# A change to a kernel

A Trainium2 kernel in Tile for eight cores. Each change is traced through the code before it is run; then its result is given, and at the end why.

## The inputs

From the reference program:

~~~python
D_MODEL = 2048
BATCH = 1
SEQ = 256
DEPTH = 2
HEAD_DIM = 128
N_HEADS = D_MODEL // HEAD_DIM
MIX_WIDTH = N_HEADS * HEAD_DIM
N_SB_HEADS = N_HEADS // 2
N_FOX_HEADS = N_HEADS - N_SB_HEADS
SB_WIDTH = N_SB_HEADS * HEAD_DIM
FOX_WIDTH = N_FOX_HEADS * HEAD_DIM
P_IN = 3 * SB_WIDTH + 4 * FOX_WIDTH + N_FOX_HEADS
D_FF = (11 * D_MODEL) // 4
N_EXPERTS = 8
TOP_K = 2
D_FF_EXPERT = D_MODEL // 2
BLOCK_Q = 128
N_QUERY_CHUNKS = 8
NORM_EPS = 1e-6
kernel_name = "hybrid_stickbreak_fox_moe_trunk"
_drawn_inputs = setup_float32
def setup_float32(seed: int = 0) -> dict:
    key = jax.random.key(0)
    ks = jax.random.split(key, 20)
    n_dense = (DEPTH + 1) // 2
    n_moe = DEPTH // 2
    nrm = jax.random.normal
    f32 = jnp.float32
    def gain(k, shape):
        return 1.0 + 0.02 * nrm(k, shape, f32)
    return {
        "x": nrm(ks[0], (BATCH, SEQ, D_MODEL), f32),
        "attn_norm": gain(ks[1], (DEPTH, D_MODEL)),
        "w_in": nrm(ks[2], (DEPTH, D_MODEL, P_IN), f32) * D_MODEL ** -0.5,
        "b_forget": 0.1 * nrm(ks[3], (DEPTH, N_FOX_HEADS), f32),
        "fox_q_norm": gain(ks[4], (DEPTH, HEAD_DIM)),
        "fox_k_norm": gain(ks[5], (DEPTH, HEAD_DIM)),
        "sb_out_norm": gain(ks[6], (DEPTH, SB_WIDTH)),
        "fox_out_norm": gain(ks[7], (DEPTH, FOX_WIDTH)),
        "w_out": nrm(ks[8], (DEPTH, MIX_WIDTH, D_MODEL), f32) * MIX_WIDTH ** -0.5,
        "ffn_norm": gain(ks[9], (DEPTH, D_MODEL)),
        "dense_w_gate": nrm(ks[10], (n_dense, D_MODEL, D_FF), f32) * D_MODEL ** -0.5,
        "dense_w_up": nrm(ks[11], (n_dense, D_MODEL, D_FF), f32) * D_MODEL ** -0.5,
        "dense_w_down": nrm(ks[12], (n_dense, D_FF, D_MODEL), f32) * D_FF ** -0.5,
        "router_w": nrm(ks[13], (n_moe, D_MODEL, N_EXPERTS), f32) * D_MODEL ** -0.5,
        "moe_w_gate": nrm(ks[14], (n_moe, N_EXPERTS, D_MODEL, D_FF_EXPERT), f32) * D_MODEL ** -0.5,
        "moe_w_up": nrm(ks[15], (n_moe, N_EXPERTS, D_MODEL, D_FF_EXPERT), f32) * D_MODEL ** -0.5,
        "moe_w_down": nrm(ks[16], (n_moe, N_EXPERTS, D_FF_EXPERT, D_MODEL), f32) * D_FF_EXPERT ** -0.5,
        "final_norm": gain(ks[17], (D_MODEL,)),
    }
def setup_float32(seed=0):
    import zlib
    import numpy as np
    out = dict(_drawn_inputs(seed))
    spreads = {}
    factors = {'fox_q_norm': 7.249, 'fox_k_norm': 4.584, 'fox_out_norm': 2.913, 'final_norm': 2.826}
    for name, (base, spread) in spreads.items():
        noise = np.random.default_rng([zlib.crc32(name.encode()), seed]).standard_normal(out[name].shape)
        drawn = base * np.exp(spread * noise) if base else spread * noise
        out[name] = __import__('jax').numpy.asarray(drawn.astype(out[name].dtype))
    for name, factor in factors.items():
        out[name] = (out[name] * factor).astype(out[name].dtype)
    return out
def setup_inputs():
    return {k: jnp.asarray(v).astype(jnp.bfloat16) for k, v in setup_float32(0).items()}
~~~

## The kernel

This version passes the check below.

~~~python
import concourse.tile as tile
import concourse.bass as bass
from concourse import mybir
BF = mybir.dt.bfloat16
HF = mybir.dt.float16
F32 = mybir.dt.float32
ALU = mybir.AluOpType
ACT = mybir.ActivationFunctionType
AX = mybir.AxisListType
A8 = ("core_a", "core_b", "hbm")
GROUPS = [list(range(8))]
P = 128
EPS = 1e-6
SCALE = 128 ** -0.5
NEG = -30000.0
NX = 11
CAP = 64
def input_shard_spec():
    return {
        "attn_norm": (None, A8),
        "ffn_norm": (None, A8),
        "final_norm": (A8,),
        "sb_out_norm": (None, A8),
        "fox_out_norm": (None, A8),
        "b_forget": (None, A8),
        "w_out": (None, None, A8),
        "dense_w_gate": (None, None, A8),
        "dense_w_up": (None, None, A8),
        "dense_w_down": (None, A8, None),
        "router_w": (None, A8, None),
        "moe_w_gate": (None, A8, None, None),
        "moe_w_up": (None, A8, None, None),
        "moe_w_down": (None, A8, None, None),
    }
def kernel(tc, ins, outs):
    nc = tc.nc
    out = outs[0]
    pid = nc.sync.partition_id()
    pidv = nc.vector.partition_id()
    pidp = nc.tensor.partition_id()
    slot_to = [(8 + j - pidv) % 8 for j in range(7)]
    slot_of = [y + (pidv + (y + 1)) // 8 for y in range(7)]
    from contextlib import ExitStack
    with ExitStack() as st:
        wp = st.enter_context(tc.sbuf_pool(name="wp", bufs=1))
        cp = st.enter_context(tc.sbuf_pool(name="cp", bufs=1))
        ap_ = st.enter_context(tc.sbuf_pool(name="ap", bufs=2))
        mp = st.enter_context(tc.psum_pool(name="mp", bufs=1))
        xn = cp.tile([P, 2, 256], BF, name="xn")
        gr0 = cp.tile([4, P], BF, name="gr0")
        gr = cp.tile([14, P], BF, name="gr")
        wf = cp.tile([P, 3, 2, 8], BF, name="wf")
        bfr = cp.tile([1, 2], BF, name="bfr")
        with nc.allow_non_contiguous_dma(reason="small"):
            nc.sync.dma_start(out=xn[:], in_=ins["x"][0, :, bass.ds(pid * 256, 256)].rearrange("(b p) c -> p b c", p=P))
            nc.scalar.dma_start(out=gr0[:], in_=ins["attn_norm"].rearrange("l (j p) -> (l j) p", p=P))
            for l in range(2):
                nc.sync.dma_start(out=wf[:, l], in_=ins["w_in"][l, bass.ds(pid * 256, 256), 7168:7176].rearrange("(j p) e -> p j e", p=P))
        nc.scalar.preload_act_table_set("natural_log_exp_and_others")
        def late_loads():
            with nc.allow_non_contiguous_dma(reason="small"):
                nc.sync.dma_start(out=gr[0:4, :], in_=ins["ffn_norm"].rearrange("l (j p) -> (l j) p", p=P))
                nc.sync.dma_start(out=gr[4:6, :], in_=ins["final_norm"].rearrange("(j p) -> j p", p=P))
                nc.sync.dma_start(out=gr[6:8, :], in_=ins["sb_out_norm"][:, :])
                nc.sync.dma_start(out=gr[8:10, :], in_=ins["fox_out_norm"][:, :])
                nc.sync.dma_start(out=gr[10:12, :], in_=ins["fox_q_norm"][:, :])
                nc.sync.dma_start(out=gr[12:14, :], in_=ins["fox_k_norm"][:, :])
                nc.sync.dma_start(out=wf[:, 2], in_=ins["router_w"][0].rearrange("(j p) e -> p j e", p=P))
                nc.sync.dma_start(out=bfr[:], in_=ins["b_forget"].rearrange("l o -> o l"))
        hist = []
        clock = [4.0]
        w_at = {}
        def wdma(key, cost, o, i):
            d = nc.sync.dma_start(out=o, in_=i)
            clock[0] += cost
            w_at.setdefault(key, []).append(clock[0])
            if len(hist) >= 2:
                tc.add_manual_dep(d.ins, hist[-2].ins.name, mybir.DependencyInfo(mybir.DependencyClass.Sync, mybir.DependencyReason.DATA), reason="throttle")
            hist.append(d)
        win = {}
        wout = {}
        def load_attn(l, tag):
            w = wp.tile([P, 16, 896], BF, name=f"win{l}", tag=tag)
            win[l] = w
            src = ins["w_in"][l].rearrange("(t p) c -> p t c", p=P)
            for k in range(8):
                if l == 0 and k == 2:
                    late_loads()
                wdma(f"in{l}", 1.5, w[:, 2 * k:2 * k + 2, :], src[:, 2 * k:2 * k + 2, bass.ds(pid * 896, 896)])
            wo = wp.tile([P, 8, 2, 256], BF, name=f"wout{l}", tag=f"wout{l}")
            wout[l] = wo
            for j in range(2):
                wdma(f"out{l}", 1.9, wo[:, :, j, :], ins["w_out"][l, j * 1024:(j + 1) * 1024, :].rearrange("(r p) c -> p r c", p=P))
        def split(key, o, i, n):
            step = 16 // n
            for k in range(n):
                wdma(key, 2.88e6 / n / 290e3, o[:, k * step:(k + 1) * step], i[:, k * step:(k + 1) * step])
        load_attn(0, "a")
        wg0 = wp.tile([P, 16, 704], BF, name="wg0", tag="c")
        split("dg", wg0[:], ins["dense_w_gate"][0].rearrange("(t p) c -> p t c", p=P), 8)
        wu0 = wp.tile([P, 16, 704], BF, name="wu0", tag="d")
        split("du", wu0[:], ins["dense_w_up"][0].rearrange("(t p) c -> p t c", p=P), 8)
        wd0 = wp.tile([P, 6, 2048], BF, name="wd0", tag="e")
        for t in range(5):
            wdma("dd", 1.8, wd0[:, t], ins["dense_w_down"][0, t * P:(t + 1) * P, :])
        wdma("dd", 0.9, wd0[0:64, 5], ins["dense_w_down"][0, 640:704, :])
        load_attn(1, "f")
        ua = wp.tile([P, 7, 2, 1024], BF, name="ua", tag="a")
        ub = wp.tile([P, 2, 2, 1024], BF, name="ub", tag="wout0")
        uc = wp.tile([P, 5, 2, 1024], BF, name="uc", tag="c")
        ud = wp.tile([P, 5, 2, 1024], BF, name="ud", tag="d")
        ue = wp.tile([P, 6, 2048], BF, name="ue", tag="e")
        gsrc = ins["moe_w_gate"][0, 0].rearrange("(u t p) c -> p u t c", p=P, t=2)
        usrc = ins["moe_w_up"][0, 0].rearrange("(u t p) c -> p u t c", p=P, t=2)
        gu_ = [ua[:, k] for k in range(7)] + [ub[:, 0]]
        uu_ = [uc[:, k] for k in range(5)] + [ud[:, k] for k in range(3)]
        du_ = [ud[:, 3 + k].rearrange("p t c -> p (t c)") for k in range(2)] + [ue[:, k] for k in range(6)]
        for k in range(8):
            wdma("mg", 1.8, gu_[k], gsrc[:, k])
        for q in range(2):
            for k in range(8):
                wdma(f"mu{q}", 0.9, uu_[k][:, :, q * 512:(q + 1) * 512], usrc[:, k, :, q * 512:(q + 1) * 512])
        for k in range(8):
            wdma("md", 1.8, du_[k], ins["moe_w_down"][0, 0, k * P:(k + 1) * P, :])
        g = nc.gpsimd
        ident = cp.tile([P, P], F32, name="ident")
        g.memset(ident[:], 0.0)
        g.affine_select(out=ident[:], in_=ident[:], compare_op=ALU.not_equal, fill=1.0, base=0, pattern=[[-1, P]], channel_multiplier=1)
        identb = cp.tile([P, P], BF, name="identb")
        nc.vector.tensor_copy(identb[:], ident[:])
        identh = cp.tile([P, P], HF, name="identh")
        nc.vector.tensor_copy(identh[:], ident[:])
        ones = cp.tile([P, P], F32, name="ones")
        nc.vector.memset(ones[:], 1.0)
        nones = cp.tile([P, P], HF, name="nones")
        nc.vector.memset(nones[:], -1.0)
        onesb = cp.tile([P, P], BF, name="onesb")
        nc.vector.memset(onesb[:], 1.0)
        ntri = cp.tile([P, P], HF, name="ntri")
        g.affine_select(out=ntri[:], in_=nones[:], compare_op=ALU.is_ge, fill=0.0, base=0, pattern=[[-1, P]], channel_multiplier=1)
        onesh = cp.tile([P, P], HF, name="onesh")
        nc.vector.memset(onesh[:], 1.0)
        triu = cp.tile([P, P], HF, name="triu")
        g.affine_select(out=triu[:], in_=onesh[:], compare_op=ALU.is_ge, fill=0.0, base=0, pattern=[[1, P]], channel_multiplier=-1)
        epsd = cp.tile([P, P], F32, name="epsd")
        nc.vector.tensor_scalar_mul(epsd[:], ident[:], 128 * EPS)
        zb = cp.tile([P, P], BF, name="zb")
        nc.vector.memset(zb[:], 0.0)
        nms = cp.tile([P, P], BF, name="nms")
        g.affine_select(out=nms[:], in_=zb[:], compare_op=ALU.is_gt, fill=NEG, base=0, pattern=[[1, P]], channel_multiplier=-1)
        nmf = cp.tile([P, P], BF, name="nmf")
        g.affine_select(out=nmf[:], in_=zb[:], compare_op=ALU.is_ge, fill=NEG, base=0, pattern=[[-1, P]], channel_multiplier=1)
        hids = [cp.tile([P, 8, P], HF, name=f"hid{b}") for b in range(2)]
        for b in range(2):
            g.memset(hids[b][64:128, 5, :], 0.0)
        g.memset(wd0[64:128, 5], 0.0)
        epst = cp.tile([P, 1], F32, name="epst")
        nc.vector.memset(epst[:], EPS)
        def ps(b, tag="mm", dt=F32):
            return mp.tile([P, 512 if dt == F32 else 1024], dt, name=f"ps_{tag}{b}", tag=f"{tag}{b}", bufs=2 if tag == "mm" else 1)
        def sb(shape, dt, name, tag=None, bufs=1):
            return ap_.tile(list(shape), dt, name=name, tag=tag or name, bufs=bufs)
        def w1(name, b, n=256):
            return sb([P, n], F32, f"{name}{b}", "w1", 10)
        def h5(name, b, dt=HF, n=256):
            return sb([P, n], dt, f"{name}{b}", "h5", 14)
        def big(name, b, shape, dt):
            return sb(shape, dt, f"{name}{b}", f"big{b}", 1)
        gn = cp.tile([P, 18], F32, name="gn")
        gqs = cp.tile([P, 2], F32, name="gqs")
        wfg = cp.tile([P, 3, 2, 8], F32, name="wfg")
        bff = cp.tile([1, 2], F32, name="bff")
        bfo = cp.tile([P, 2], F32, name="bfo")
        def fold(i):
            for j in range(2):
                gi = (0, 2, 6)[i] + j
                nc.vector.tensor_scalar_mul(wfg[:, i, j, :], wf[:, i, j, :], gn[:, gi:gi + 1])
        def early_prep():
            gps = ps(0, "sm", BF)
            nc.tensor.transpose(gps[:, 0:4], gr0[:], identb[0:4, 0:4])
            nc.vector.tensor_copy(gn[:, 0:4], gps[:, 0:4])
        def late_prep():
            gps = ps(0, "sm", BF)
            nc.tensor.transpose(gps[:, 0:14], gr[:], identb[0:14, 0:14])
            nc.vector.tensor_copy(gn[:, 4:18], gps[:, 0:14])
            nc.vector.tensor_scalar_mul(gqs[:], gn[:, 14:16], SCALE)
            fold(1)
            fold(2)
            nc.vector.tensor_copy(bff[:], bfr[:])
            bps = ps(1, "sm")
            nc.tensor.matmul(bps[:, 0:2], ones[0:1, :], bff[:], start=True, stop=True)
            nc.vector.tensor_copy(bfo[:], bps[:, 0:2])
        msgs = [cp.tile([P, 140], F32, name=f"msg{b}") for b in range(2)]
        for b in range(2):
            nc.vector.memset(msgs[b][:, 128:140], 0.0)
        iota1 = cp.tile([P, P], F32, name="iota1")
        g.iota(iota1[:], pattern=[[1, P]], base=1, channel_multiplier=0, allow_small_or_imprecise_dtypes=True)
        hfin = [cp.tile([P, 2, P], F32, name=f"hfin{b}") for b in range(2)]
        hres = [cp.tile([P, 2, P], F32, name=f"hres{b}") for b in range(2)]
        flat = lambda t: t.rearrange("p j t -> p (j t)")
        def rsqrt(o, i, scale):
            nc.scalar.activation(o, i, ACT.Ln, bias=epst[:], scale=scale)
            nc.scalar.activation(o, o, ACT.Exp, scale=-0.5)
        MM = 0.066
        AGT = 3.2
        rbuf = [[cp.tile([P, 8, 140], F32, name=f"rb{b}{k}") for k in range(2)] for b in range(2)]
        cc = st.enter_context(tc.collective(replica_groups=GROUPS, shared_outs=[r[:] for rr in rbuf for r in rr], sems=NX * 2))
        turn = [0, 0]
        def exchange(b, mine, n, dt, **kw):
            k = turn[b]
            turn[b] += 1
            full = rbuf[b][k % 2]
            view = full[:].rearrange("p r f -> p (r f)")
            view = (view if dt == F32 else view.bitcast(HF))[:, 0:8 * n].rearrange("p (r f) -> p r f", r=8)
            sem = cc.sems[b * NX + k]
            i = cc.remote_dma_broadcast_einops(view, mine, remote_sem=sem, **kw)
            cc.wait_inc(sem, i, acquire=[view])
            return view
        def allgather(b, mine, n, nm):
            return exchange(b, mine, n, mine.dtype, repeat="R p f -> S p R f")
        def row_stats(b, h, wi):
            sq = w1("sq", b)
            nc.scalar.activation(sq[:], flat(h[:]), ACT.Square)
            sps = ps(b, "sm")
            nm = 1
            if wi is not None:
                nm = 9
                for j in range(2):
                    nc.tensor.matmul(sps[:, 1:9], h[:, j, :], wfg[:, wi, j, :], start=(j == 0), stop=(j == 1))
            for j in range(2):
                nc.tensor.matmul(sps[:, 0:1], sq[:, j * P:(j + 1) * P], ones[:, 0:1], start=(j == 0), stop=(j == 1))
            return sps, nm
        def send_norm(b, gi, wi):
            m = msgs[b]
            msg = m[:, 0:128].bitcast(HF)
            nc.vector.tensor_scalar_mul(msg[:, 0:P], hres[b][:, 0, :], gn[:, gi:gi + 1])
            nc.vector.tensor_scalar_mul(msg[:, P:2 * P], hres[b][:, 1, :], gn[:, gi + 1:gi + 2])
            sps, nm = row_stats(b, hres[b], wi)
            nc.vector.tensor_copy(m[:, 128:128 + nm], sps[:, 0:nm])
            return allgather(b, m[:], 140, "rcv")
        def send_nat(b, h, gi, wi):
            hg = h5("fhg", b)
            for j in range(2):
                nc.vector.tensor_scalar_mul(hg[:, j * P:(j + 1) * P], h[:, j, :], gn[:, gi + j:gi + j + 1])
            m = msgs[b]
            tps = ps(b, "at", HF)
            for j in range(2):
                nc.tensor.transpose(tps[:, j * P:(j + 1) * P], hg[:, j * P:(j + 1) * P], identh[:])
            sps, nm = row_stats(b, h, wi)
            nc.vector.tensor_copy(m[:, 0:128].bitcast(HF)[:, 0:256], tps[:, 0:256])
            nc.vector.tensor_copy(m[:, 128:128 + nm], sps[:, 0:nm])
            return allgather(b, m[:], 140, "rcv")
        def stats(b, rcv, n=9):
            s = sb([P, 12], F32, f"st{b}")
            nc.vector.tensor_reduce(out=s[:, 0:n], in_=rcv[:, :, 128:128 + n].rearrange("p r e -> p e r"), op=ALU.add, axis=AX.X)
            rstd = sb([P, 1], F32, f"rstd{b}")
            rsqrt(rstd[:], s[:, 0:1], 1.0 / 2048)
            return s, rstd
        def bcast(b, col, nm):
            dg = h5("dg", b, F32, P)
            nc.vector.tensor_scalar_mul(dg[:], ident[:], col)
            bp = ps(b, "sm")
            nc.tensor.matmul(bp[:, 0:P], ones[:], dg[:], start=True, stop=True)
            R = sb([P, P], F32, f"{nm}{b}")
            nc.scalar.copy(R[:], bp[:, 0:P])
            return R
        def ktiles(rcv):
            rb = rcv[:, :, 0:128].bitcast(HF)
            return lambda t: rb[:, t // 2, (t % 2) * P:(t % 2 + 1) * P]
        def attention(l, b, rcv, cache):
            w = win[l]
            kt = ktiles(rcv)
            arr = w_at[f"in{l}"]
            acc = [ps(b), ps(b)]
            def mm(j, t, first):
                nc.tensor.matmul(acc[j // 4][:, (j % 4) * P:(j % 4 + 1) * P], w[:, t, j * P:(j + 1) * P], kt(t), start=first, stop=(t == 15), skip_group_check=True)
            s = None
            snd = big("snd", b, [P, 8, P], F32)
            nc.vector.memset(snd[:], 0.0)
            if l == 0:
                for t in range(16):
                    yield ("at", arr[t // 2])
                    for j in range(7):
                        mm(j, t, t == 0 and j % 4 == 0)
                    if t == 0:
                        s, rstd = stats(b, rcv)
                    yield ("pe", 7 * MM)
            else:
                for j in range(7):
                    yield ("at", arr[7])
                    for t in range(16):
                        mm(j, t, t == 0 and j % 4 == 0)
                    if j == 0:
                        s, rstd = stats(b, rcv)
                    yield ("pe", 16 * MM)
            for j in range(7):
                nc.vector.tensor_copy(snd[:, bass.ds(slot_to[j], 1), :].rearrange("p s t -> p (s t)"), acc[j // 4][:, (j % 4) * P:(j % 4 + 1) * P])
            rec = exchange(b, snd[:], P, F32, rearrange="R p S f -> S p R f")
            R = bcast(b, rstd[:], "R")
            if l == 0 and b == 0:
                late_prep()
            f4 = sb([P, 4], F32, f"f4{b}")
            nc.vector.scalar_tensor_tensor(f4[:, 0:1], s[:, bass.ds(pidv + 1, 1)], rstd[:], bfo[:, l:l + 1], ALU.mult, ALU.add)
            nc.vector.tensor_scalar(f4[:, 2:3], f4[:, 0:1], -1.0, 0.0, ALU.mult, ALU.max)
            nc.vector.scalar_tensor_tensor(f4[:, 1:2], f4[:, 2:3], 2.0, f4[:, 0:1], ALU.mult, ALU.add)
            nc.scalar.activation(f4[:, 1:2], f4[:, 1:2], ACT.Exp, scale=-1.0)
            nc.scalar.activation(f4[:, 1:2], f4[:, 1:2], ACT.Ln, bias=1.0)
            nc.vector.tensor_add(f4[:, 3:4], f4[:, 1:2], f4[:, 2:3])
            nlf = sb([P, P], HF, f"nlf{b}")
            nc.vector.tensor_scalar_mul(nlf[:], ones[:], f4[:, 3:4])
            yield ("pe", 0.3)
            yield ("lat", 1.6 + AGT, 0)
            part = lambda y: rec[:, bass.ds(slot_of[y], 1), :].rearrange("p s t -> p (s t)")
            kv = sb([P, 512], F32, f"kv{b}")
            sbqk = kv[:, 0:128].bitcast(HF).rearrange("p (a t) -> p a t", a=2)
            nc.vector.scalar_tensor_tensor(sbqk[:, 0, :], part(0), SCALE, R[:], ALU.mult, ALU.mult)
            nc.vector.tensor_mul(sbqk[:, 1, :], part(1), R[:])
            fqf = w1("fqf", b)
            nc.vector.tensor_mul(fqf[:, 0:P], part(3), R[:])
            nc.vector.tensor_mul(fqf[:, P:256], part(4), R[:])
            fsq = w1("fsq", b)
            nc.scalar.activation(fsq[:], fqf[:], ACT.Square)
            vT = h5("vT", b)
            nc.vector.tensor_mul(vT[:, 0:P], part(2), R[:])
            nc.vector.tensor_mul(vT[:, P:256], part(5), R[:])
            sg = sb([P, P], F32, f"sg{b}")
            nc.vector.tensor_mul(sg[:], part(6), R[:])
            while 0 not in cache and b == 1:
                yield ("pe", 0)
            cache[b, "k"] = sbqk
            n = b + 1
            z = ps(b, "at")
            for kb in range(n):
                o = z[:, kb * P:(kb + 1) * P]
                nc.tensor.matmul(o, cache[kb, "k"][:, 1, :], sbqk[:, 0, :], start=(kb == 0), stop=(kb != b), skip_group_check=True)
                if kb == b:
                    nc.tensor.matmul(o, identb[:], nms[:], start=False, stop=True, skip_group_check=True)
            az = w1("az", b)
            nc.scalar.activation(az[:, 0:n * P], z[:, 0:n * P], ACT.Abs)
            nc.scalar.activation(az[:, 0:n * P], az[:, 0:n * P], ACT.Exp, scale=-1.0)
            nc.scalar.activation(az[:, 0:n * P], az[:, 0:n * P], ACT.Ln, bias=1.0)
            sp = h5("sp", b)
            nc.vector.scalar_tensor_tensor(sp[:, 0:n * P], z[:, 0:n * P], 0.0, az[:, 0:n * P], ALU.max, ALU.add)
            yield ("pe", 3 * MM, 0)
            yield ("lat", 0.5, 0)
            fps = ps(b, "sm")
            nc.tensor.matmul(fps[:, 0:256], ones[:], fsq[:], start=True, stop=True)
            rq = w1("rq", b)
            rsqrt(rq[:], fps[:, 0:256], 1.0 / 128)
            fxqk = kv[:, 128:384].rearrange("p (a t) -> p a t", a=2)
            nc.vector.scalar_tensor_tensor(fxqk[:, 0, :], fqf[:, 0:P], gqs[:, l:l + 1], rq[:, 0:P], ALU.mult, ALU.mult)
            nc.vector.scalar_tensor_tensor(fxqk[:, 1, :], fqf[:, P:2 * P], gn[:, 16 + l:17 + l], rq[:, P:2 * P], ALU.mult, ALU.mult)
            yield ("pe", 8 * MM, 0)
            vps = ps(b, "sm", HF)
            for h in range(2):
                nc.tensor.transpose(vps[:, h * P:(h + 1) * P], vT[:, h * P:(h + 1) * P], identh[:])
            v = kv[:, 384:512].bitcast(HF)
            nc.vector.tensor_copy(v[:], vps[:, 0:256])
            yield ("pe", 2 * MM, 0)
            yield ("lat", 0.5, 0)
            for kb in range(n):
                for jb in range(kb, n):
                    nc.tensor.matmul(z[:, kb * P:(kb + 1) * P], (ntri if jb == kb else nones)[:], sp[:, jb * P:(jb + 1) * P], start=False, stop=(jb == n - 1), skip_group_check=True)
            wT = h5("wT", b)
            nc.scalar.activation(wT[:, 0:n * P], z[:, 0:n * P], ACT.Exp)
            cache[b, "f"] = fxqk
            cache[b, "v"] = v
            cache[b, "n"] = nlf
            cache[b] = True
            L = ps(b)
            for kb in range(n):
                o = L[:, kb * P:(kb + 1) * P]
                nc.tensor.matmul(o, fxqk[:, 0, :], cache[kb, "f"][:, 1, :], start=True, stop=False)
                if kb == b:
                    nc.tensor.matmul(o, identb[:], nmf[:], start=False, stop=False)
                for jb in range(kb + 1):
                    nc.tensor.matmul(o, cache[jb, "n"][:], (triu if jb == kb else onesh)[:], start=False, stop=(jb == kb))
            sm = sb([P, 4], F32, f"sm{b}")
            nc.vector.tensor_reduce(out=sm[:, 0:1], in_=L[:, 0:n * P], op=ALU.max, axis=AX.X, negate=True)
            pb = h5("pb", b)
            nc.scalar.activation(pb[:, 0:n * P], L[:, 0:n * P], ACT.Exp, bias=sm[:, 0:1], accum_out=sm[:, 1:2])
            nc.vector.tensor_scalar(sm[:, 2:3], sm[:, 1:2], sm[:, 1:2], 128 * EPS, ALU.mult, ALU.mult)
            ds = h5("ds", b, F32, P)
            nc.vector.tensor_scalar_mul(ds[:], ident[:], sm[:, 2:3])
            nc.scalar.activation(sg[:], sg[:], ACT.Exp, scale=-1.0)
            nc.vector.tensor_scalar_min(sg[:], sg[:], 1e18)
            nc.scalar.activation(sg[:], sg[:], ACT.Ln, bias=1.0)
            nc.scalar.activation(sg[:], sg[:], ACT.Exp, scale=-1.0)
            oT = ps(b, "at")
            for kb in range(n):
                nc.tensor.matmul(oT[:, 0:P], cache[kb, "v"][:, 0:P], wT[:, kb * P:(kb + 1) * P], start=(kb == 0), stop=(kb == n - 1))
            osq = h5("osq", b, BF)
            yield ("pe", 28 * MM, 0)
            yield ("lat", 1.1, 0)
            pt = ps(b, "sm", HF)
            for kb in range(n):
                nc.tensor.transpose(pt[:, kb * P:(kb + 1) * P], pb[:, kb * P:(kb + 1) * P], identh[:])
            pT = h5("pT", b)
            nc.vector.tensor_copy(pT[:, 0:n * P], pt[:, 0:n * P])
            yield ("pe", 2 * MM, 0)
            yield ("lat", 0.5, 0)
            for kb in range(n):
                nc.tensor.matmul(oT[:, P:2 * P], cache[kb, "v"][:, P:2 * P], pT[:, kb * P:(kb + 1) * P], start=(kb == 0), stop=(kb == n - 1))
            nc.scalar.activation(osq[:], oT[:, 0:256], ACT.Square)
            yield ("pe", 2 * MM, 0)
            yield ("lat", 0.6, 0)
            oss = ps(b, "sm")
            nc.tensor.matmul(oss[:, 0:P], onesb[:], osq[:, 0:P], start=True, stop=False)
            nc.tensor.matmul(oss[:, 0:P], ones[:], epsd[:], start=False, stop=True)
            nc.tensor.matmul(oss[:, P:256], ones[:], ds[:], start=True, stop=False)
            nc.tensor.matmul(oss[:, P:256], onesb[:], osq[:, P:256], start=False, stop=True)
            ors = w1("ors", b)
            nc.scalar.activation(ors[:], oss[:, 0:256], ACT.Ln, scale=1.0 / 128)
            nc.scalar.activation(ors[:], ors[:], ACT.Exp, scale=-0.5)
            om = h5("om", b)
            nc.vector.tensor_mul(sg[:], sg[:], ors[:, P:256])
            nc.vector.scalar_tensor_tensor(om[:, 0:P], oT[:, 0:P], gn[:, 10 + l:11 + l], ors[:, 0:P], ALU.mult, ALU.mult)
            nc.vector.scalar_tensor_tensor(om[:, P:256], oT[:, P:256], gn[:, 12 + l:13 + l], sg[:], ALU.mult, ALU.mult)
            orcv = allgather(b, om[:], 256, "orcv")
            yield ("pe", 10 * MM)
            yield ("lat", 1.2 + AGT)
            yield ("at", w_at[f"out{l}"][0])
            w = wout[l]
            hp = ps(b)
            for c in range(2):
                for t in range(16):
                    nc.tensor.matmul(hp[:, c * P:(c + 1) * P], w[:, t // 2, t % 2, c * P:(c + 1) * P], orcv[:, t // 2, (t % 2) * P:(t % 2 + 1) * P], start=(t == 0), stop=(t == 15))
                yield ("pe", 16 * MM)
            yield ("lat", 0.4, 0)
            hf = flat(hres[b][:])
            nc.vector.tensor_add(hf, hp[:, 0:256], hf)
        def act_group(b, gu, R, Ru, hid, nt, parts=P):
            m = parts
            N = nt * P
            f = lambda t: t.rearrange("p (a t) -> p a t", t=P)
            br = lambda r: r[0:m, :].unsqueeze(1).to_broadcast([m, nt, P])
            x = w1("gx", b)[0:m, 0:N]
            u = w1("gu", b)[0:m, 0:N]
            e = w1("ge", b)[0:m, 0:N]
            nc.vector.tensor_mul(f(x), f(gu[0:m, 0:N]), br(R))
            nc.scalar.activation(e, x, ACT.Exp, scale=-1.0)
            nc.vector.tensor_mul(f(u), f(gu[0:m, N:2 * N]), br(Ru))
            nc.vector.tensor_scalar_min(e, e, 1e18)
            nc.scalar.activation(e, e, ACT.Ln, bias=1.0)
            nc.scalar.activation(e, e, ACT.Exp, scale=-1.0)
            nc.vector.tensor_mul(u, u, x)
            nc.vector.tensor_mul(hid, u, e)
        def ffn_down(b, hid, kt, w, arr):
            ym = big("ym", b, [P, 8, 256], HF)
            for q in range(4):
                yield ("at", arr)
                yp = ps(b)
                for c in range(4):
                    ct = q * 4 + c
                    for t in range(kt):
                        nc.tensor.matmul(yp[:, c * P:(c + 1) * P], w[t][:, ct * P:(ct + 1) * P], hid[:, t, :], start=(t == 0), stop=(t == kt - 1))
                    if c == 3:
                        dst = ym[:, 2 * q:2 * q + 2, :].rearrange("p s c -> p (s c)")
                        if q % 2 == 0:
                            nc.scalar.copy(dst, yp[:])
                        else:
                            nc.vector.tensor_copy(dst, yp[:])
                    if c % 2 == 1:
                        yield ("pe", 2 * kt * MM)
            yield from reduce_partials(b, ym, hres[b])
        def reduce_partials(b, ym, dst):
            yr = exchange(b, ym[:], 256, HF, rearrange="R p S f -> S p R f")
            yield ("lat", 0.5 + AGT, 0)
            sp_ = ps(b, "sm")
            for r in range(8):
                nc.tensor.matmul(sp_[:, 0:256], identh[:], yr[:, r, :], start=(r == 0), stop=(r == 7))
            nc.vector.tensor_add(flat(dst[:]), sp_[:, 0:256], flat(hres[b][:]))
            yield ("pe", 16 * MM, 0)
            yield ("lat", 0.5, 0)
        def dense(b, rcv):
            kt = ktiles(rcv)
            hid = hids[b]
            R = None
            for q in range(3):
                gu = ps(b)
                n = 2 if q < 2 else 1
                for i, wv in enumerate((wg0, wu0)):
                    yield ("at", w_at["du"][-1] if i else w_at["dg"][-1])
                    for c in range(n):
                        m = 2 * q + c
                        for t in range(16):
                            nc.tensor.matmul(gu[:, (i * n + c) * P:(i * n + c + 1) * P], wv[:, t, m * P:(m + 1) * P], kt(t), start=(t == 0), stop=(t == 15))
                        if R is None:
                            s, rstd = stats(b, rcv, 1)
                        yield ("pe", 16 * MM)
                    if R is None:
                        R = bcast(b, rstd[:], "R")
                if q == 2:
                    for i, wv in enumerate((wg0, wu0)):
                        for t in range(16):
                            nc.tensor.matmul(gu[0:64, (2 + i) * P:(3 + i) * P], wv[:, t, 640:704], kt(t), start=(t == 0), stop=(t == 15))
                        yield ("pe", 16 * MM)
                act_group(b, gu, R[:], R[:], flat(hid[:, 2 * q:2 * q + n, :]), n)
                if q == 2:
                    act_group(b, gu[:, 256:512], R[:], R[:], hid[0:64, 5, :], 1, 64)
            yield ("lat", 1.7)
            yield from ffn_down(b, hid, 6, [wd0[:, t] for t in range(6)], w_at["dd"][5])
        def moe(b, rcv):
            mt = rcv[:, :, 0:128].bitcast(HF)
            s, rstd = stats(b, rcv)
            lg = sb([P, 8], F32, f"lg{b}")
            nc.vector.tensor_scalar_mul(lg[:], s[:, 1:9], rstd[:])
            m8 = sb([P, 8], F32, f"m8{b}")
            nc.vector.max(m8[:], lg[:])
            sel = sb([P, 8], HF, f"sel{b}")
            nc.vector.tensor_scalar(sel[:], lg[:], m8[:, 1:2], None, ALU.is_ge)
            cps = ps(b, "sm")
            nc.tensor.matmul(cps[:, 0:1], triu[:], sel[:, bass.ds(pidp, 1)], start=True, stop=True)
            gt = sb([P, 8], F32, f"gt{b}")
            nm = sb([P, 8], F32, f"nm{b}")
            nc.vector.tensor_scalar(nm[:, 4:5], lg[:, bass.ds(pidv, 1)], m8[:, 1:2], rstd[:], ALU.is_ge, ALU.mult)
            nc.vector.tensor_copy(nm[:, 5:6], cps[:, 0:1])
            Pr = sb([P, CAP], HF, f"Pr{b}")
            nc.vector.tensor_scalar(Pr[:], iota1[:, 0:CAP], nm[:, 5:6], nm[:, 4:5], ALU.is_equal, ALU.mult)
            yield ("pe", 0.1, 0)
            yield ("lat", 0.6, 0)
            kv = sb([P, 512], F32, f"kv{b}")
            mT = kv[:].bitcast(HF).rearrange("p (t c) -> p t c", c=CAP)
            for i in range(2):
                gp = ps(b)
                for t in range(8):
                    k = i * 8 + t
                    nc.tensor.matmul(gp[:, t * CAP:(t + 1) * CAP], mt[:, k // 2, (k % 2) * P:(k % 2 + 1) * P], Pr[:], start=True, stop=True)
                dst = mT[:, 8 * i:8 * i + 8, :].rearrange("p t c -> p (t c)")
                if i == 0:
                    nc.vector.tensor_copy(dst, gp[:])
                else:
                    nc.scalar.copy(dst, gp[:])
            nc.vector.tensor_scalar_mul(nm[:, 0:1], m8[:, 0:1], -1.0)
            ex = sb([P, 8], F32, f"ex{b}")
            nc.scalar.activation(ex[:], lg[:], ACT.Exp, bias=nm[:, 0:1])
            nc.vector.scalar_tensor_tensor(gt[:], lg[:], m8[:, 1:2], ex[:], ALU.is_ge, ALU.mult, accum_out=nm[:, 1:2])
            nc.vector.reciprocal(nm[:, 2:3], nm[:, 1:2])
            nc.vector.tensor_mul(nm[:, 3:4], gt[:, bass.ds(pidv, 1)], nm[:, 2:3])
            Pg = sb([P, CAP], HF, f"Pg{b}")
            nc.vector.tensor_scalar(Pg[:], iota1[:, 0:CAP], nm[:, 5:6], nm[:, 3:4], ALU.is_equal, ALU.mult)
            yield ("pe", 16 * MM / 2)
            yield ("lat", 0.8)
            hid = hids[b]
            w8 = lambda t: t.rearrange("p (a t) -> p a t", t=CAP)
            for q in range(2):
                gu = ps(b)
                for i, w in enumerate((gu_, uu_)):
                    for c in range(4):
                        yield ("at", w_at[f"mu{q}"][7] if i else w_at["mg"][7])
                        ft = q * 4 + c
                        for t in range(16):
                            nc.tensor.matmul(gu[:, (i * 4 + c) * CAP:(i * 4 + c + 1) * CAP], w[t // 2][:, t % 2, ft * P:(ft + 1) * P], mT[:, t, :], start=(t == 0), stop=(t == 15))
                        yield ("pe", 16 * MM / 2)
                e = w1("ge", b)
                u = w1("gu", b)
                nc.scalar.activation(e[:], gu[:, 0:256], ACT.Exp, scale=-1.0)
                nc.vector.tensor_copy(u[:], gu[:, 256:512])
                nc.vector.tensor_scalar_min(e[:], e[:], 1e18)
                nc.scalar.activation(e[:], e[:], ACT.Ln, bias=1.0)
                nc.scalar.activation(e[:], e[:], ACT.Exp, scale=-1.0)
                nc.vector.tensor_mul(u[:], gu[:, 0:256], u[:])
                nc.vector.tensor_mul(hid[:, 4 * q:4 * q + 4, 0:CAP], w8(u[:]), w8(e[:]))
                if q == 0:
                    tps = ps(b, "sm", HF)
                    nc.tensor.transpose(tps[0:CAP, 0:P], Pg[:], identh[:])
                    S = sb([CAP, P], HF, f"S{b}")
                    nc.vector.tensor_copy(S[:], tps[0:CAP, 0:P])
            yield ("lat", 1.5)
            ym = big("ym", b, [P, 8, 256], HF)
            yn = rbuf[b][(turn[b] - 1) % 2][0:CAP].rearrange("p r f -> p (r f)").bitcast(HF)[:, 0:2048]
            def scatter(q):
                sc = ps(b, "at")
                for c in range(4):
                    nc.tensor.matmul(sc[:, c * P:(c + 1) * P], yn[:, q * 512 + c * P:q * 512 + (c + 1) * P], S[:], start=True, stop=True)
                dst = ym[:, 2 * q:2 * q + 2, :].rearrange("p s c -> p (s c)")
                if q % 2 == 0:
                    nc.vector.tensor_copy(dst, sc[:])
                else:
                    nc.scalar.copy(dst, sc[:])
            for q in range(4):
                yield ("at", w_at["md"][7])
                yp = ps(b)
                for t in range(8):
                    nc.tensor.matmul(yp[0:CAP, :], hid[:, t, 0:CAP], du_[t][:, q * 512:(q + 1) * 512], start=(t == 0), stop=(t == 7))
                    if t % 4 == 3:
                        yield ("pe", 16 * MM)
                if q % 2 == 0:
                    nc.scalar.copy(yn[:, q * 512:(q + 1) * 512], yp[0:CAP, :])
                else:
                    nc.vector.tensor_copy(yn[:, q * 512:(q + 1) * 512], yp[0:CAP, :])
                if q > 0:
                    scatter(q - 1)
                    yield ("pe", 4 * MM)
            yield ("lat", 0.7, 0)
            scatter(3)
            yield ("pe", 4 * MM)
            yield from reduce_partials(b, ym, hfin[b])
        def final(b):
            rcv = send_nat(b, hfin[b], 8, None)
            yield ("lat", 1.0 + AGT, 0)
            s, rstd = stats(b, rcv, 1)
            o = big("o", b, [P, 8, 256], BF)
            nc.vector.tensor_scalar_mul(o[:, 0:4], rcv[:, 0:4, 0:128].bitcast(HF), rstd[:])
            nc.scalar.activation(o[:, 4:8], rcv[:, 4:8, 0:128].bitcast(HF), ACT.Copy, scale=rstd[:])
            nc.sync.dma_start(out=out[0, b * P:(b + 1) * P, :], in_=o[:].rearrange("p r c -> p (r c)"))
        caches = [{}, {}]
        def block(b):
            tp_ = ps(b, "sm", BF)
            for j in range(2):
                nc.tensor.transpose(tp_[:, j * P:(j + 1) * P], xn[:, b, j * P:(j + 1) * P], identb[:])
            nc.vector.tensor_copy(flat(hres[b][:]), tp_[:, 0:256])
            if b == 0:
                early_prep()
                fold(0)
            for l in range(2):
                rcv = send_norm(b, 2 * l, l)
                yield ("pe", 0.5)
                yield ("lat", 1.5 + AGT)
                yield from attention(l, b, rcv, caches[l])
                if l == 0:
                    rcv = send_norm(b, 4, None)
                else:
                    rcv = send_nat(b, hres[b], 6, 2)
                yield ("pe", 0.5, 0)
                yield ("lat", 1.5 + AGT, 0 if l else 1)
                yield from (dense if l == 0 else moe)(b, rcv)
            yield from final(b)
        with tc.manual_schedule(engines={mybir.EngineType.PE}):
            T = 0.0
            live = {b: block(b) for b in range(2)}
            ready = {b: 0.0 for b in range(2)}
            kinds = {b: 0 for b in range(2)}
            while live:
                ok = [b for b in live if ready[b] <= T + 1e-9]
                if not ok:
                    T = min(ready[b] for b in live)
                    continue
                b = min(ok, key=lambda q: (kinds[q], turn[q], q))
                try:
                    kind, x, *cls = next(live[b])
                    kinds[b] = cls[0] if cls else 1
                except StopIteration:
                    del live[b]
                    continue
                if kind == "pe":
                    T += x
                    if x == 0:
                        ready[b] = T + 0.3
                elif kind == "lat":
                    ready[b] = T + x
                else:
                    ready[b] = max(T, x)
~~~

## The check

Each version is built for the chip and then run in the instruction-level simulator with its race detector on. The run must end, and the outputs must be finite and agree with the reference within bounds. A version can fail by a data race, a semaphore race, a deadlock, NaN or inf, wrong values, a read of memory that it has not written, or a refusal by the build. The simulator fills memory that was never written with NaN and refuses most reads of bytes that still belong to an earlier tile. Tile gives a tile its slot at its first write; tiles of one tag take their slots in the order in which the code first writes them, while other ready work may be reordered; a deadlock over slots is found when the kernel is built. The race detector takes semaphore waits and drains, with what follows from them, as order. Queue order serves between TensorE's matmuls and transposes, except in the row-tile case below; on another engine it does not order a compute instruction's write after an earlier compute instruction's read, whatever the distance. It also counts as data races, when nothing orders them, two engines on one PSUM bank and 32-partition quadrant, reads included; two matmuls from different row tiles of one tiling mode into one bank and quadrant; and two Pool instructions in which different Q7 cores both read or both write the same 16 partitions, the cores being counted from each operand's start partition. A wait on an engine's compute instruction covers its earlier compute instructions. Most reads of SBUF or PSUM bytes last written under another tensor's name are refused, padding included.

## Change 1, to the kernel above

~~~diff
--- before.py
+++ after.py
@@ -636,7 +636,7 @@
                 if not ok:
                     T = min(ready[b] for b in live)
                     continue
-                b = min(ok, key=lambda q: (kinds[q], turn[q], q))
+                b = min(ok, key=lambda q: (kinds[q], turn[q] - 9 * (q == 0), q))
                 try:
                     kind, x, *cls = next(live[b])
                     kinds[b] = cls[0] if cls else 1
~~~

### Trace

1. The diff has one hunk. In the PE `manual_schedule` loop the key `(kinds[q], turn[q], q)` becomes `(kinds[q], turn[q] - 9 * (q == 0), q)`. No buffer, bank, semaphore, shape or tag changes. What changes is the order in which the two generators are traced, and therefore the PE order and the first-write order of shared or cross-read tags.

2. Effect on selection. `turn` counts exchanges, 11 per block (5 in layer 0; norm, snd, om, nat and reduce in layer 1; final). The old key favoured the block with fewer exchanges. The new one gives, with kinds equal, block 0 whenever `turn[0] - 9 <= turn[1]`. With turn[0]=6 and turn[1]=4, old picks block 1 and new picks block 0 (-3 < 4). Only kind 0 on block 1 alone, or block 0 not being ready, still lets block 1 in.

3. Receive buffers. `rbuf[b][k % 2]`, `cc.sems[b * NX + k]` and `turn[b]` are indexed per block, so each block's own exchange sequence stays as it was. Every core traces the same order. This closes.

4. Do shared tags run out? "w1" has 10 slots; a block holds two across yields (fqf, fsq). "h5" has 14; a block holds at most about seven (sp, wT, pb, ds, osq, pT, om). Two blocks fit, so neither tag is the problem.

5. Which tiles of block 0 are read by block 1? `cache[kb, "k"]`, `"f"` and `"v"` are views of `kv = sb([P, 512], F32, f"kv{b}")`, tag kv0, bufs=1. `moe(0)` allocates kv0 again for `mT`. The only guard is `while 0 not in cache and b == 1`, which stops block 1 running early; nothing stops block 0 from reaching moe before block 1 has read layer 1's kv0. Is that reached?

6. Weight clocks: in0 16, out0 19.8, dg 29.7, du 39.7, dd 49.6, in1 61.6, mg 79.8, mu0 87, mu1 94.2, md 108.6.
Layer 0: block 0's projection ends near 17, its attention near 29, out near 35.4, and dense starts at 41. Block 1 passes `cache[0]` near 25.7 and ends attention near 32.5. Layer 1's kv0 is first written far later, so the layer 0 reuse closes.

7. Dense: block 0 runs 12.7 of gate/up work, 41 to 53.7, then down to about 62 (turn[0]=5), reduce near 66, `send_norm` near 69 (turn[0]=6), ready near 74. Block 1, filling gaps, finishes gate/up near 74 and is ready for down near 76, with turn[1]=4.

8. Here the keys part. Old: block 1's down wins at 76. New: block 0's seven projection chunks (7.4) run to about 82. Block 1's down then takes 82 to about 89.5, its reduce is near 94, its `send_norm` near 95, and it is ready for layer 1 near 100. Block 0's kind-0 steps start at 86.8: it writes layer 1's kv0, sends om near 94, runs out near 98.4 to 100.5, `send_nat` near 102, and is ready for moe near 107.

9. Block 1's projection chunks fill 100 to about 110; then come `("pe", 0.3)` and `("lat", 1.6 + AGT, 0)`, so its `nc.tensor.matmul(o, cache[kb, "k"][:, 1, :], ...)` comes near 115. Block 0's moe enters at 107 as kind 0, waits 0.6, and near 108.6 traces the gather and `nc.vector.tensor_copy(dst, gp[:])` into the new kv0. Near 110 its matmuls reading `mT` follow, since mg and mu0 have arrived and key (1, 9-9=0) beats block 1. The margin is about 5 units, more than the rounding here.

10. Consequence: the new kv0 can be written only after the old kv0 is released, and release depends on all accessors, block 1's z, L and oT matmuls included. Those sit later in the fixed PE order than block 0's matmuls reading `mT`. The `mT` matmuls wait for the copy, the copy for the slot, the slot for block 1's matmuls, and these for the PE order. That is a cycle, not a stale read, because the slot is withheld.

11. Similar reuse elsewhere: nlf0 is read by block 1 too, but moe writes no nlf, so it closes. The PSUM tags mm, sm and at are per block, and no block reads the other's.

12. Weighing: kv0 with one slot gives a cycle independent of run-time timing, since the trace order is fixed at build time. The forecast is a deadlock over slots found at the build. The remaining doubt is the hand-run clock.

Verdict before the run: it deadlocks (chance of passing: 10 in 100).

### Result

The version deadlocked.

~~~text
concourse.bass_interp.DeadlockException: Deadlock detected!
Tile kv0_2010 (needed by I-2020, InstTensorCopy from kernel.py::531) is waiting for a slot of tag 'kv0' (without tag= or offset=, a tile's tag is its name) of pool 'ap' (bufs=1); all of that tag's slots are held by kv0_1701.
If the tiles on a line above must be live at the same time, raise bufs= for their tag or give some of them another tag.
Core 0, ins I-2056, InstMatmult from kernel.py::553 deadlocked waiting for instruction I-2020, InstTensorCopy from kernel.py::531 to complete in instruction I-2056
Core 0, ins I-2057, InstMatmult from kernel.py::553 deadlocked waiting for instruction I-2020, InstTensorCopy from kernel.py::531 to complete in instruction I-2057
Core 0, ins I-2057, InstMatmult from kernel.py::553 deadlocked waiting for instruction I-2056, InstMatmult from kernel.py::553 to start in instruction I-2057
Core 0, ins I-2058, InstMatmult from kernel.py::553 deadlocked waiting for instruction I-2057, InstMatmult from kernel.py::553 to start in instruction I-2058
Core 0, ins I-2061, InstMatmult from kernel.py::553 deadlocked waiting for instruction I-2020, Ins
~~~

## Trying a fix

Steps 9 and 10 found this: kv0_2010 is `mT`'s tile in block 0's `moe`, kv0_1701 likely layer 1's attention tile, I-2020 the gather copy, and I-2056 likely the first gate matmul, placed ahead of block 1's reads. `mT` needs a slot that block 1 never reads.

~~~diff
--- before.py
+++ after.py
@@ -520,6 +520,5 @@
             yield ("pe", 0.1, 0)
             yield ("lat", 0.6, 0)
-            kv = sb([P, 512], F32, f"kv{b}")
-            mT = kv[:].bitcast(HF).rearrange("p (t c) -> p t c", c=CAP)
+            mT = big("mT", b, [P, 16, CAP], HF)
             for i in range(2):
                 gp = ps(b)
~~~

`mT` now follows `snd` in the block's own `big` tag, and `ym` follows `mT`. The readers of `snd` and `mT` come earlier in that block's trace than the next first write, so no cycle returns. `mT` takes 2048 bytes of a 4096-byte slot, so SBUF does not grow, where a second kv slot per block would add 4096 bytes to a nearly full SBUF. The new key stays. The remaining risk is another reuse behind this one. Chance of passing: 88 in 100.

The patched version passed the check.

The run confirms that no slot cycle is left with the new key in place; the patched version was not run on a chip. It does not prove the traced clock times. The patch cures the fault for the check. It gives up no part of the change and adds no wait that matters: `ym` already depended on the readers of `mT` through `hid`. Another place to mend is layer 1's `kv` of block 0, which takes the slot that block 1 reads in layer 0 and is kept apart by the clock alone.

## Why change 1 failed

The rule is that a tile of a tag with `bufs=1` gets its slot only when all uses of the tile before it are done, while `manual_schedule` fixes the PE order to the trace order. A use of the old tile that PE reaches after a matmul needing the new one closes a cycle. The message's slot line gives the first half, the code the second.

In the passing kernel the key favoured the block with fewer exchanges, which likely placed block 1's readers first. No line enforced that order.

On a chip. The build stops while the instructions are being ordered, so no program exists and nothing reaches a chip.

The trace in hindsight. The forecast was right, and by the real cause. Steps 5, 9 and 10 decided it, and they hold.

One step is false. Step 11: "The PSUM tags mm, sm and at are per block, and no block reads the other's". `late_prep`, called from block 0, takes `ps(1, "sm")`, writes it and copies it to `bfo`, so sm1 has a user in block 0.

Recounted, the weight clocks, 11 exchanges and `turn[0]` = 9 at moe hold. The doubt over the hand-run clock is settled as to order. Its times, such as 108.6 against 115, were not checked by any run. The patched version does not depend on them for moe, since block 1 reads no tile of big0.

To carry over. When a change alters the priority between two interleaved generators under a fixed PE order, list each tile of one that the other reads, and find the later tile that takes its slot: the next of the tag where `bufs=1`, the next or a later one where there are more slots. Check that the PE instructions that need this later tile, directly or through other engines, are placed after the PE reads of the old one. A first write on an engine whose order is not fixed may be traced earlier and simply waits for the slot.
